# A change to a kernel

A Trainium2 kernel in raw Bass. Each change is traced through the code before it is run; then its result is given, and at the end why.

## The inputs

From the reference program:

~~~python
D_MODEL = 1024
BATCH = 1
SEQ = 512
DEPTH = 1
DEC_BATCH = 1
DEC_SEQ = 64
PAST_LEN = 256
CHUNK = 64
GLA_HEADS = 4
GLA_DK = 64
GLA_DV = 128
GLA_LOWRANK = 16
GLA_TAU = 16.0
GLA_BLOCK = 16
ATT_HEADS = 8
ATT_KV_HEADS = 2
ATT_HD = 64
IDX_HEADS = 4
IDX_DIM = 64
TOPK_MAX = 256
D_FF = 2816
EPS = 1e-6
GLA_QK = GLA_HEADS * GLA_DK
GLA_V = GLA_HEADS * GLA_DV
ATT_Q = ATT_HEADS * ATT_HD
ATT_KV = ATT_KV_HEADS * ATT_HD
MIX_WIDTH = GLA_V + ATT_Q
IN_WIDTH = 2 * GLA_QK + GLA_V + GLA_LOWRANK + GLA_V + ATT_Q + 2 * ATT_KV + IDX_HEADS * IDX_DIM + IDX_DIM + IDX_HEADS
kernel_name = 'hybrid_gla_dsa_macaron_stream_step'
_drawn_inputs = setup_inputs
def setup_inputs(seed: int = 0) -> dict:
    key = jax.random.key(seed)
    ks = iter(jax.random.split(key, 40))
    f32 = jnp.float32
    def nrm(shape, scale):
        return jax.random.normal(next(ks), shape, f32) * scale
    def gain(shape):
        return 1.0 + 0.02 * jax.random.normal(next(ks), shape, f32)
    D = D_MODEL
    return {
        'x_prompt': nrm((BATCH, SEQ, D), 1.0),
        'x_sample': nrm((DEC_BATCH, DEC_SEQ, D), 1.0),
        'c_prompt': nrm((BATCH, D), 1.0),
        'c_sample': nrm((DEC_BATCH, D), 1.0),
        'cache_k': nrm((DEPTH, DEC_BATCH, PAST_LEN, ATT_KV_HEADS, ATT_HD), 1.0),
        'cache_v': nrm((DEPTH, DEC_BATCH, PAST_LEN, ATT_KV_HEADS, ATT_HD), 1.0),
        'cache_idx_k': nrm((DEPTH, DEC_BATCH, PAST_LEN, IDX_DIM), 1.0),
        'state_gla': nrm((DEPTH, DEC_BATCH, GLA_HEADS, GLA_DK, GLA_DV), 0.5),
        'w_ada': nrm((DEPTH, D, 9 * D), 0.5 * D ** -0.5),
        'b_ada': nrm((DEPTH, 9 * D), 0.02),
        'g_ffn1': gain((DEPTH, D)),
        'w1_gate': nrm((DEPTH, D, D_FF), D ** -0.5),
        'w1_up': nrm((DEPTH, D, D_FF), D ** -0.5),
        'w1_down': nrm((DEPTH, D_FF, D), D_FF ** -0.5),
        'g_mix': gain((DEPTH, D)),
        'w_in': nrm((DEPTH, D, IN_WIDTH), D ** -0.5),
        'w_a2': nrm((DEPTH, GLA_LOWRANK, GLA_QK), GLA_LOWRANK ** -0.5),
        'b_a': nrm((DEPTH, GLA_QK), 0.1),
        'g_gla': gain((DEPTH, GLA_DV)),
        'g_q': gain((DEPTH, ATT_HD)),
        'g_k': gain((DEPTH, ATT_HD)),
        'w_out': nrm((DEPTH, MIX_WIDTH, D), MIX_WIDTH ** -0.5),
        'g_ffn2': gain((DEPTH, D)),
        'w2_gate': nrm((DEPTH, D, D_FF), D ** -0.5),
        'w2_up': nrm((DEPTH, D, D_FF), D ** -0.5),
        'w2_down': nrm((DEPTH, D_FF, D), D_FF ** -0.5),
        'g_out': gain((DEPTH, D)),
    }
def setup_inputs(seed=0):
    import zlib
    import numpy as np
    out = dict(_drawn_inputs(seed))
    spreads = {}
    factors = {'cache_k': 23.844,
     'state_gla': 3.783,
     'g_ffn1': 8.0,
     'g_gla': 179.603,
     'g_q': 200.0,
     'g_k': 25.048,
     'g_ffn2': 22.531,
     'g_out': 21.742,
     'cache_v': 8.0,
     'cache_idx_k': 6.005}
    for name, (base, spread) in spreads.items():
        noise = np.random.default_rng([zlib.crc32(name.encode()), seed]).standard_normal(out[name].shape)
        drawn = base * np.exp(spread * noise) if base else spread * noise
        out[name] = __import__('jax').numpy.asarray(drawn.astype(out[name].dtype))
    for name, factor in factors.items():
        out[name] = (out[name] * factor).astype(out[name].dtype)
    return out
~~~

## The kernel

This version passes the check below. Parts that the changes do not touch are left out, as marked.

~~~python
from contextlib import ExitStack
import numpy as np
import concourse.bass as bass
from concourse import mybir
ALU = mybir.AluOpType
ACT = mybir.ActivationFunctionType
F32 = mybir.dt.float32
F32R = mybir.dt.float32r
I32 = mybir.dt.int32
P = 128
D = 1024
KD = D // P
DFF = 2816
NF = DFF // P
NPROMPT = 512
NSAMPLE = 64
T = NPROMPT + NSAMPLE
HALF = T // 2
PAST = 256
LSAMPLE = PAST + NSAMPLE
CREDIT = 2
SPARE = 2
GLA_HEADS, GLA_DK, GLA_DV, LOWRANK, GBLOCK = 4, 64, 128, 16, 16
TAU = 16.0
HEADS, KV_HEADS, HD = 8, 2, 64
PER_KV = HEADS // KV_HEADS
IDX_HEADS = 4
EPS = 1e-6
TOPK_PROMPT = min(256, NPROMPT // 4)
TOPK_SAMPLE = min(256, LSAMPLE // 4)
INADMISSIBLE = -3.0e38
TAKEN = -3.4e38
DROPPED = -1.0e30
IQ, IK, GA, AK, AV, AQ, GQ, GK, GV, GR = 0, 2, 3, 4, 5, 6, 10, 12, 14, 18
NZ = 22
START_PAIRS = KD // 2
NPAIR = (9 * KD - KD) // 2
BESIDE = NPAIR - START_PAIRS
MIXER_LOADS = 16 * 7
DOWN_PARTS = ((0, 6), (6, 5), (11, 6), (17, 5))
TILES = [(P * i, P, P * (i + 1), TOPK_PROMPT // 8) for i in range(4)] + [(NPROMPT, NSAMPLE, LSAMPLE, TOPK_SAMPLE // 8)]
SAMPLE = 4
CONST_AT = {}
# ... lines 44 to 46 left out
NCONST = sum(w for _, w in CONST_AT.values())
def program(nc, I, O):
    with ExitStack() as ctx:
        at = [-(-nc.sbuf_base // 64) * 64]
        def place(name, shape, dt=F32, offset=None):
            size = 4 * int(np.prod(shape[1:]))
            if offset is None:
                offset = at[0]
                at[0] += -(-size // 32) * 32
            return nc.alloc_sbuf_tensor_at(name, list(shape), dt, offset=offset)
# ... lines 57 to 98 left out
        iw = place("iw", [P, 4, 32])
        k_dec = place("k_dec", [P, 2, T])
        w_a2 = place("w_a2", [LOWRANK, 2 * P])
        small = place("small", [P, 8])
        etot = place("etot", [P, 2, T // GBLOCK])
        state_at = at[0]
        state = place("state", [P, 2, 9, 2 * GLA_DV])
        stats = place("stats", [P, 2, 4])
        top = place("top", [P, 4, 8])
        state_in = place("state_in", [P, 2, GLA_DV])
        assert at[0] <= nc.sbuf_usable_end
        after = at[0]
        at[0] = state_at
        decay = place("decay", [P, 2, T])
        exp_q = place("exp_q", [P, 2, T])
        exp_k = place("exp_k", [P, 2, T])
        exp_end = place("exp_end", [P, 2, T])
        assert at[0] <= after
        at[0] = h_at
        gla_square = place("gla_square", [P, GLA_HEADS, T])
        v_tok = place("v_tok", [P, 2, 4 * GLA_DV])
        k_tok = place("k_tok", [P, 2 * P])
        k_block = place("k_block", [P, 8, 2 * P])
        attn = place("attn", [P, 2, GLA_HEADS, P])
        assert at[0] <= g_at
        probs_t = place("probs_t", [P, 4, PER_KV, P], F32, offset=ada_at)
        def c(name, rows=P):
            a, w = CONST_AT[name]
            return const[0:rows, a:a + w]
# ... lines 128 to 134 left out
        acc = ctx.enter_context(nc.psum_tensor("acc", [P, 4, 512], F32))
        aux = ctx.enter_context(nc.psum_tensor("aux", [P, 4, 512], F32))
        def sem(name):
            return ctx.enter_context(nc.semaphore(name))
        def accumulator(b):
            return acc[:, 2 * b:2 * b + 2, 0:HALF]
        def wide(b):
            return aux[:, 2 * b:2 * b + 2, 0:HALF]
        def halves(ap):
            return ap.rearrange("p (a n) -> p a n", a=2)
# ... lines 145 to 149 left out
        rounded, split, used = sem("rounded"), sem("split"), sem("used")
# ... lines 151 to 158 left out
        z_ready, mix_rounded, mix_ready = sem("z_ready"), sem("mix_rounded"), sem("mix_ready")
# ... lines 160 to 164 left out
        qk_sq, qk_ss, qk_rms, qk_rstd, qk_wide, qk_ready = (
            sem(n) for n in ("qk_sq", "qk_ss", "qk_rms", "qk_rstd", "qk_wide", "qk_ready"))
        v_turned, v_ready = sem("v_turned"), sem("v_ready")
        tok_made, tok_ready, block_ready, attn_made, attn_ready, u_made, s_ready, inter_made, o_ready, s_first = (
            sem(n) for n in ("tok_made", "tok_ready", "block_ready", "attn_made", "attn_ready", "u_made",
                             "s_ready", "inter_made", "o_ready", "s_first"))
        o_within = sem("o_within")
        gla_sq, gla_ss, gla_rms, gla_rstd, gla_wide, gla_silu = (
            sem(n) for n in ("gla_sq", "gla_ss", "gla_rms", "gla_rstd", "gla_wide", "gla_silu"))
        s_made, s_biased, p_exp, p_ready, pT_made, pT_ready, pv_made, att_ready = (
            sem(n) for n in ("s_made", "s_biased", "p_exp", "p_ready", "pT_made", "pT_ready", "pv_made",
                             "att_ready"))
        y_ready = sem("y_ready")
        stored, y_stored = sem("stored"), [sem(f"y_stored{n}") for n in range(4)]
        act_step, vec_step = sem("act_step"), sem("vec_step")
        FFN1, DOWN1, Z0, WOUT, FFN2, DOWN2 = np.cumsum([0, 2 * NF, 4 * KD, NZ, KD, 2 * NF]).tolist()
        SLOTS = len(TILES) * HEADS
        STEPS = T // GBLOCK
        def gla_steps(m):
            return [2 * m, 2 * m + 1] if m < 4 else [m + 4] if m + 4 < STEPS + 3 else []
        def state_slot(n):
            return (n + n // (NPROMPT // GBLOCK)) % 9
        def first_free(n):
            return n - 7 + n // (NPROMPT // GBLOCK)
        block = ctx.enter_context(nc.Block())
        @block.sync
        def _(sp):
            def load(u, slot, source, nk=KD):
                sp.wait_ge(split, u + 1)
                sp.dma_start(raw[:, slot, 0:nk, :], source.rearrange("p (k n) -> p k n", k=nk)).then_inc(raw_in[slot], 16)
            def load_pair(p):
                sp.wait_ge(ada_used, p + SPARE)
                sp.dma_start(ada[:, :, :], I["w_ada_pairs"][p + START_PAIRS].rearrange("p (k n) -> p k n", k=KD)).then_inc(ada_in, 16)
            def load_ffn(n, first, down_first):
# ... lines 199 to 214 left out
            def load_units(n):
                sp.dma_start(ada_units[:, half * n:half * n + half, :, :],
                             I["w_ada_units"][:, half * n:half * n + half, :].rearrange("p m (k n) -> p m k n", k=KD)
                             ).then_inc(start_in[n], 16)
            def load_start_pairs(n):
                sp.dma_start(ada_pairs[:, 2 * n:2 * n + 2, :, :],
                             I["w_ada_pairs"][2 * n:2 * n + 2].rearrange("m p (k n) -> p m k n", k=KD)
                             ).then_inc(start_in[2 + n], 16)
# ... lines 223 to 228 left out
            with sp.Fori(0, 2) as i:
                for j in range(2):
                    load(i * 2 + (Z0 + j), j, I["w_in"][i * 2 + j])
                load_pair(i + (NF + KD // 2))
            sp.wait_ge(used, Z0 + CREDIT)
            for dst, name in ((const[:, :], "const"), (small[:, 0:6], "small"), (w_a2[:, :], "w_a2"),
                              (kT_sample[:, 0:PAST], "cache_kT"), (ikT_sample[:, 0:PAST], "cache_ikT"),
# ... lines 236 to 242 left out
            sp.wait_ge(v_ready, 2)
            sp.dma_start(O["ikT"], z[0:HD, IK, :]).then_inc(stored, 16)
            sp.dma_start(O["vT"], z[:, AV, :]).then_inc(stored, 16)
            sp.wait_ge(qk_ready, 5)
            sp.dma_start(O["kT"], z[:, AK, :]).then_inc(stored, 16)
            sp.wait_ge(s_ready, NPROMPT // GBLOCK)
            for r in range(2):
                rows = slice(GLA_DK * r, GLA_DK * (r + 1))
                sp.dma_start(O["state_prompt"][rows], state[rows, :, (NPROMPT // GBLOCK) % 9, GLA_DV * r:GLA_DV * (r + 1)]).then_inc(stored, 16)
            sp.wait_ge(s_ready, STEPS)
            for r in range(2):
                rows = slice(GLA_DK * r, GLA_DK * (r + 1))
                sp.dma_start(O["state_sample"][rows], state[rows, :, (STEPS + 1) % 9, GLA_DV * r:GLA_DV * (r + 1)]).then_inc(stored, 16)
            with sp.Fori(1, KD // 2) as i:
                for j in range(2):
                    load(i * 2 + (WOUT + j), j, I["w_out"][i * 2 + j])
            load_ffn(2, FFN2, DOWN2)
            for k in range(KD):
                sp.wait_ge(y_ready, k + 1)
                sp.dma_start(O["yT"][:, k, :], tmp_a[:, k % 2, :] if k % 4 < 2 else tmp_b[:, k % 2, :]).then_inc(y_stored[k % 4], 16)
            for n in range(4):
                sp.wait_ge(y_stored[n], 16 * KD // 4)
            sp.wait_ge(stored, 16 * 7)
        @block.gpsimd
        def _(pool):
            pool.sem_inc(split, CREDIT)
            pool.memset(ones[:, :], 1.0).then_inc(consts_ready, 1)
            pool.memset(eps[:, :], EPS).then_inc(consts_ready, 1)
            def low_half(u, slot, nk=KD):
                pool.wait_ge(rounded, u + 1)
                pool.tensor_tensor(w_lo[:, slot, 0:nk, :], raw[:, slot, 0:nk, :], w_hi[:, slot, 0:nk, :].bitcast(F32),
                                   ALU.subtract).then_inc(split, 1)
            def ahead(first, down_first, next_size):
                with pool.Fori(0, NF // 2 - 1) as i:
                    for s in range(4):
                        low_half(i * 4 + (first + 2 + s), s % 2)
                for s in range(4):
                    low_half(down_first - 2 + s, s % 2, KD if s < 2 else DOWN_PARTS[s % 2][1])
                with pool.Fori(0, KD // 2 - 1) as i:
                    for q in range(8):
                        low_half(i * 8 + (down_first + 2 + q), q % 2, DOWN_PARTS[q % 2][1])
                for q in range(6):
                    low_half(down_first + 4 * KD - 6 + q, q % 2, DOWN_PARTS[q % 2][1])
                for s in range(2 if next_size else 0):
                    low_half(down_first + 4 * KD + s, s, next_size)
            def paired(first, count):
                with pool.Fori(0, count // 2) as i:
                    for s in range(2):
                        low_half(i * 2 + (first + s), s)
            def scale_odd(n):
                pool.wait_ge(rstd_ready, n + 1)
                for k in range(1, KD, 2):
                    if k > 1:
                        pool.wait_ge(shifted, KD * n + k - 1)
                    pool.tensor_tensor(tmp_a[:, 1, :], x[:, k, :], rstd[:, :], ALU.mult).then_inc(scaled_odd, 1)
            for s in range(2):
                low_half(s, s)
            scale_odd(0)
            ahead(FFN1, DOWN1, KD)
            scale_odd(1)
            paired(Z0 + 2, NZ)
            pool.wait_ge(mixer_in, MIXER_LOADS)
            for i, (t0, nt, _, _) in enumerate(TILES):
                for half in range(nt // (4 * GBLOCK)):
                    blocks = slice(4 * half, 4 * half + 4)
                    pool.wait_ge(tok_ready, i + 1)
                    if i:
                        pool.wait_ge(u_made, 8 * i - 4 + 4 * half)
                    pool.tensor_tensor(
                        k_block[0:nt, blocks, :],
                        k_tok[0:nt, :].rearrange("p (o n) -> p o n", o=1).to_broadcast([nt, 4, 2 * P]),
                        c("block", nt)[:, blocks].rearrange("p (n o) -> p n o", o=1).to_broadcast([nt, 4, 2 * P]),
                        ALU.mult).then_inc(block_ready, 1)
            paired(WOUT + 2, KD)
            scale_odd(2)
            ahead(FFN2, DOWN2, 0)
        @block.scalar
        def _(act):
            steps = [0]
            for s in (z_ready, silu_ready):
                act.sem_inc(s, SPARE)
            def settle(ins):
                steps[0] += 1
                ins.then_inc(act_step, 1)
                act.wait_ge(act_step, steps[0])
            def round_unit(n, u, slot, nk=KD):
                act.wait_ge(raw_in[slot], n)
                act.wait_ge(used, u + 1)
                act.activation(w_hi[:, slot, 0:nk, :], raw[:, slot, 0:nk, :], ACT.Copy).then_inc(rounded, 1)
            def round_next(u, slot, nk=KD):
                round_unit(16 * (u // 2 + 1), u, slot, nk)
            def norm(n, shift_at):
                act.wait_ge(ss_ready, n + 1)
                act.activation(halves(rstd[:, :]), aux[:, 0:2, 0:HALF], ACT.Sqrt, bias=eps[:, :], scale=1.0 / D).then_inc(rms_ready, 1)
                act.wait_ge(mod_ready, 1 + n)
                for k in range(KD):
                    act.wait_ge(scaled_odd if k % 2 else scaled_even, KD // 2 * n + k // 2 + 1)
                    if KD * n + k >= 2:
                        act.wait_ge(h_ready, KD * n + k - 1)
                    for s, cols in enumerate((slice(0, NPROMPT), slice(NPROMPT, T))):
                        ins = act.activation(tmp_b[:, k % 2, cols], tmp_a[:, k % 2, cols], ACT.Identity,
                                             bias=mod[:, shift_at + k, s:s + 1], scale=scale[:, k, s:s + 1])
                    ins.then_inc(shifted, 1)
                    if k % 2:
                        act.wait_ge(shifted, KD * n + k + 1)
                        act.activation(h_hi[:, k, :], tmp_b[:, 1, :], ACT.Copy).then_inc(h_rounded, 1)
            def ffn(n, first, down_first, next_size):
                done = NF * (n - 1)
                def silu(f):
                    act.wait_ge(used, f * 2 + (first + 1 + CREDIT))
                    act.wait_ge(g_full, f + (done + SPARE))
                    act.activation(halves(tmp_a[:, 0, :]), accumulator(0), ACT.Silu).then_inc(silu_ready, 1)
                act.preload_act_table(ACT.Silu)
                with act.Fori(0, NF // 2 - 1) as i:
                    for s in range(4):
                        round_unit(i * 32 + (8 * first + 16 * (s // 2) + 32), i * 4 + (first + 2 + s), s % 2)
                        if s % 2 == 0:
                            silu(i * 2 + s // 2)
                for s in range(4):
                    round_next(down_first - 2 + s, s % 2, KD if s < 2 else DOWN_PARTS[s % 2][1])
                    if s % 2 == 0:
                        silu(NF - 2 + s // 2)
                with act.Fori(0, KD // 2 - 1) as i:
                    for q in range(8):
                        round_unit(i * 64 + (8 * down_first + 16 * (q // 2) + 32), i * 8 + (down_first + 2 + q), q % 2,
                                   DOWN_PARTS[q % 2][1])
                for q in range(6):
                    round_next(down_first + 4 * KD - 6 + q, q % 2, DOWN_PARTS[q % 2][1])
                for s in range(2 if next_size else 0):
                    round_next(down_first + 4 * KD + s, s, next_size)
# ... lines 373 to 385 left out
            def z_pair(i):
                for j in range(2):
                    round_unit(i * 16 + (8 * Z0 + 32), i * 2 + (Z0 + 2 + j), j)
                    act.wait_ge(used, i * 2 + (Z0 + j + 1 + CREDIT))
                    act.activation(halves(z[:, bass.ds(i * 2 + j, 1), :].rearrange("p o n -> p (o n)")), accumulator(j),
                                   ACT.Copy).then_inc(z_ready, 1)
# ... lines 392 to 419 left out
            act.activation(exp_k[:, :, :], decay[:, :, :], ACT.Exp, scale=-1.0 / TAU).then_inc(exp_ready, 1)
            act.activation(etot[:, :, :], decay[:, :, GBLOCK - 1:T:GBLOCK], ACT.Exp, scale=1.0 / TAU).then_inc(exp_ready, 1)
            z_pair(4)
            act.wait_ge(decay_ready, 2)
            settle(act.activation(exp_end[:, :, :], exp_end[:, :, :], ACT.Exp, scale=1.0 / TAU))
            act.sem_inc(exp_ready, 1)
            act.wait_ge(v_turned, 1)
            act.activation(v_prompt[:, :, :], aux[:, 0, :].rearrange("p (i n) -> p i n", i=4), ACT.Copy).then_inc(v_ready, 1)
            act.activation(v_sample[0:NSAMPLE, 2, :], aux[0:NSAMPLE, 1, 0:P], ACT.Copy).then_inc(v_ready, 1)
            z_pair(5)
            act.wait_ge(qk_ss, 5)
            act.activation(halves(rstd[0:10, :]), aux[0:10, 2:4, 0:HALF], ACT.Sqrt, bias=eps[0:10, :],
                           scale=1.0 / HD).then_inc(qk_rms, 1)
            with act.Fori(6, NZ // 2) as i:
                z_pair(i)
            act.wait_ge(z_ready, NZ + SPARE)
            act.activation(z[:, GR:GR + 4, :], z[:, GR:GR + 4, :], ACT.Silu).then_inc(gla_silu, 1)
            def turned_tile(i):
                _, nt, _, _ = TILES[i]
                act.wait_ge(tok_made, i + 1)
                if i >= 2:
                    act.wait_ge(inter_made, 8 * (i - 1))
                if i:
                    act.wait_ge(block_ready, 2 * i)
                act.activation(v_tok[0:nt, i % 2, :], acc[0:nt, 0, :], ACT.Copy)
                act.activation(k_tok[0:nt, :], acc[0:nt, 1, 0:2 * P], ACT.Copy).then_inc(tok_ready, 1)
            def gla_out(i):
                t0, nt, _, _ = TILES[i]
                act.wait_ge(inter_made, min(8 * (i + 1), STEPS))
                for r in range(2):
                    ins = act.activation(z[:, GV + r:GV + 4:2, t0:t0 + nt],
                                         acc[:, 2 + r, 0:2 * P].rearrange("p (h n) -> p h n", h=2)[:, :, 0:nt], ACT.Copy)
                ins.then_inc(o_ready, 1)
            def gla_step(n):
                i, b = n // 8, n % 8
                if b == 2 and 1 <= i <= SAMPLE:
                    gla_out(i - 1)
                if b == 4 and i < SAMPLE:
                    turned_tile(i + 1)
                if n == STEPS + 2:
                    gla_out(SAMPLE)
            def turned(m):
# ... lines 462 to 468 left out
                if rest:
                    act.activation(probs_t[0:rest, full, r, 0:nq], src[0:rest, full, 0:nq], ACT.Copy)
                act.activation(probs_t[:, 0:full, r, 0:nq], src[:, 0:full, 0:nq], ACT.Copy).then_inc(pT_ready, 1)
            def gathered(g):
                ti, kv = g // KV_HEADS, g % KV_HEADS
                t0, nq, _, _ = TILES[ti]
                rows = slice(HD * kv, HD * kv + HD)
                act.wait_ge(pv_made, g + 1)
                act.activation(z[rows, AQ:AQ + 4, t0:t0 + nq],
                               aux[rows, 2, :].rearrange("p (r q) -> p r q", r=4)[:, :, 0:nq], ACT.Copy).then_inc(att_ready, 1)
            turned_tile(0)
            for m in range(SLOTS + 1):
                for n in gla_steps(m):
                    gla_step(n)
                if m == SLOTS - 4:
                    act.wait_ge(gla_ss, 1)
                    act.activation(halves(rstd[0:4, :]), acc[0:4, 0:2, 0:HALF], ACT.Sqrt, bias=eps[0:4, :],
                                   scale=1.0 / GLA_DV).then_inc(gla_rms, 1)
                if m < SLOTS:
                    _, nq, nk, _ = TILES[m // HEADS]
# ... lines 489 to 496 left out
            for k in range(KD):
                if k < 4:
                    act.wait_ge(gla_in_ready, 2 + 2 * GLA_HEADS)
                source = z[:, GV + k, :] if k < 4 else z[:, AQ + k - 4, :]
                act.activation(h_hi[:, k, :], source, ACT.Copy).then_inc(mix_rounded, 1)
            with act.Fori(0, KD // 2) as i:
                for s in range(2):
# ... lines 504 to 506 left out
            act.wait_ge(ss_ready, 4)
            act.activation(halves(rstd[:, :]), aux[:, 0:2, 0:HALF], ACT.Sqrt, bias=eps[:, :], scale=1.0 / D).then_inc(rms_ready, 1)
        @block.tensor
        def _(pe):
# ... lines 511 to 522 left out
            def mean_square(n):
                pe.wait_ge(sumsq_ready, [8, 16, 24, 32][n])
                for half in range(2):
                    ins = pe.matmul(aux[:, half, 0:HALF], ones[:, :], sumsq[:, HALF * half:HALF * (half + 1)],
                                    start=True, stop=True)
                ins.then_inc(ss_ready, 1)
            def pair_sums(p):
                pe.wait_ge(ada_step, p * 16 + 16)
                pe.wait_ge(ada_kept, p + SPARE)
                for s in range(2):
                    for m in range(2):
                        ins = pe.matmul(aux[:, 3, 2 * m + s:2 * m + s + 1], ada_acc[:, s, P * m:P * m + P], ones[:, 0:1],
                                        start=True, stop=True)
                ins.then_inc(ada_sum, 1)
            def ffn(n, first, down_first):
                done = NF * (n - 1)
                def hidden(f, arrives=None):
                    pe.wait_ge(silu_ready, f + (done + SPARE))
                    product(f * 2 + first, 0, 0, h_hi, h_lo, range(KD), arrives=arrives)
                    pe.wait_ge(g_full, f + (done + SPARE))
                    product(f * 2 + (first + 1), 1, 1, h_hi, h_lo, range(KD))
                    if n == 1:
                        pair_sums(f)
                hidden(0, (h_ready, 2 * KD * (n - 1)))
                hidden(1)
                with pe.Fori(1, NF // 2) as i:
                    for s in range(2):
                        hidden(i * 2 + s)
                pe.wait_ge(g_ready, NF * n + SPARE)
                with pe.Fori(0, KD // 2) as i:
                    for j in range(2):
                        pe.wait_ge(x_added, i * 2 + (2 * KD * (n - 1) + j - 1 + SPARE))
                        for q, (k0, nk) in enumerate(DOWN_PARTS):
                            product(i * 8 + (down_first + 4 * j + q), q % 2, j, g_hi, g_lo, range(k0, k0 + nk),
                                    q == 0, q == 3)
                    if n == 1:
                        pair_sums(i + NF)
                mean_square(2 * n - 1)
# ... lines 561 to 578 left out
            def z_pair(i, arrives=None):
                for j in range(2):
                    pe.wait_ge(z_ready, i * 2 + (j - 1 + SPARE))
                    product(i * 2 + (Z0 + j), j, j, h_hi, h_lo, range(KD), arrives=arrives if j == 0 else None)
# ... lines 583 to 646 left out
            def tile_scores(i):
                t0, nt, _, _ = TILES[i]
                pe.wait_ge(tok_ready, i + 1)
                for h in range(GLA_HEADS):
                    rows = slice(GLA_DK * (h % 2), GLA_DK * (h % 2) + GLA_DK)
                    ins = pe.matmul(acc[0:nt, h % 2, P * (h // 2):P * (h // 2) + nt], k_dec[rows, h // 2, t0:t0 + nt],
                                    z[rows, GQ + h // 2, t0:t0 + nt], start=True, stop=True)
                ins.then_inc(attn_made, 1)
            def addition(n):
                i, b = n // 8, n % 8
                _, nt, _, _ = TILES[i]
                pe.wait_ge(block_ready, 2 * i + b // 4 + 1)
                if n:
                    pe.wait_ge(s_ready, n)
                for j in range(2):
                    ins = pe.matmul(aux[:, 3, 256 * j:256 * j + 256], k_block[0:nt, b, P * j:P * j + P],
                                    v_tok[0:nt, i % 2, 256 * j:256 * j + 256], start=True, stop=True)
                ins.then_inc(u_made, 1)
            def within(i):
                _, nt, _, _ = TILES[i]
                pe.wait_ge(attn_ready, i + 1)
                if i:
                    pe.wait_ge(o_ready, i)
                for h in range(GLA_HEADS):
                    at_h = P * (h // 2)
                    ins = pe.matmul(acc[:, 2 + h % 2, at_h:at_h + nt], v_tok[0:nt, i % 2, P * h:P * h + P],
                                    attn[0:nt, i % 2, h, 0:nt], start=(h < 2), stop=False, skip_group_check=True)
                if nt < P:
                    ins.then_inc(o_within, 1)
                    pe.wait_ge(o_within, 1)
            def from_state(n):
                i, b = n // 8, n % 8
                t0 = TILES[i][0] + GBLOCK * b
                if n % (NPROMPT // GBLOCK) == 0:
                    pe.wait_ge(s_first, 1 + n // (NPROMPT // GBLOCK))
                else:
                    pe.wait_ge(s_ready, n)
                for h in range(GLA_HEADS):
                    r = h % 2
                    rows = slice(GLA_DK * r, GLA_DK * r + GLA_DK)
                    at_h = P * (h // 2) + GBLOCK * b
                    ins = pe.matmul(acc[:, 2 + r, at_h:at_h + GBLOCK],
                                    state[rows, h // 2, state_slot(n), GLA_DV * r:GLA_DV * (r + 1)],
                                    z[rows, GQ + h // 2, t0:t0 + GBLOCK],
                                    start=False, stop=(b == 7 or n == STEPS - 1), skip_group_check=True)
                ins.then_inc(inter_made, 1)
            def gla_addition(n):
                if n < STEPS:
                    addition(n)
            def gla_step(n):
                i, b = n // 8, n % 8
                if b == 2 and n < STEPS:
                    within(i)
                if 2 <= n < STEPS + 2:
                    from_state(n - 2)
                if b == 3 and i < SAMPLE:
                    turn_tile(i + 1)
                if b == 6 and i < SAMPLE:
                    tile_scores(i + 1)
            def gla_mean_square():
                for h in range(GLA_HEADS):
                    pe.wait_ge(gla_sq, h + 1)
                    for half in range(2):
                        ins = pe.matmul(acc[0:4, half, 0:HALF], gla_sum[:, h, :],
                                        gla_square[:, h, HALF * half:HALF * (half + 1)], start=(h == 0), stop=(h == 3))
                ins.then_inc(gla_ss, 1)
            def gla_spread_out(h):
                pe.wait_ge(gla_rstd, 1)
                if h >= 2:
                    pe.wait_ge(gla_in_ready, 2 + 2 * (h - 2) + 1)
                for half in range(2):
                    ins = pe.matmul(acc[:, 2 * (h % 2) + half, 0:HALF], gla_spread[0:4, h, :],
                                    rstd[0:4, HALF * half:HALF * (half + 1)], start=True, stop=True)
                ins.then_inc(gla_wide, 1)
# ... lines 721 to 752 left out
            def head_scores(m):
                ti, kv, r = m // HEADS, m % HEADS // PER_KV, m % PER_KV
                t0, nq, nk, _ = TILES[ti]
                rows = slice(HD * kv, HD * kv + HD)
                if m:
                    pe.wait_ge(s_biased, m)
                keys = kT_sample[rows, :] if ti == SAMPLE else z[rows, AK, 0:nk]
                pe.matmul(aux[0:nq, 0, 0:nk], z[rows, AQ + r, t0:t0 + nq], keys, start=True, stop=True).then_inc(s_made, 1)
# ... lines 761 to 790 left out
        def _(vec):
# ... lines 792 to 794 left out
            def mark(ins):
                steps[0] += 1
                ins.then_inc(vec_step, 1)
                return steps[0]
            def settle(ins):
                vec.wait_ge(vec_step, mark(ins))
            def modulate(n, scale_at, gate_at):
                wide = gains[:, n, :].rearrange("p (k o) -> p k o", o=1).to_broadcast([P, KD, 2])
                settle(vec.tensor_scalar(scale[:, :, :], mod[:, scale_at:scale_at + KD, :], 1.0, None, ALU.add))
                vec.tensor_tensor(scale[:, :, :], scale[:, :, :], wide, ALU.mult).then_inc(mod_ready, 1)
            def out_gate(gate_at, factor):
                settle(vec.tensor_scalar(gate[:, :, :], mod[:, gate_at:gate_at + KD, :], factor, None, ALU.mult))
            def norm(n):
                vec.wait_ge(rms_ready, n + 1)
                vec.reciprocal(rstd[:, :], rstd[:, :]).then_inc(rstd_ready, 1)
                vec.wait_ge(rstd_ready, n + 1)
                def scale_even(k):
                    vec.tensor_tensor(tmp_a[:, 0, :], x[:, k, :], rstd[:, :], ALU.mult).then_inc(scaled_even, 1)
                scale_even(0)
                for k in range(KD):
                    if k % 2 == 0:
                        vec.wait_ge(shifted, KD * n + k + 1)
                        rounded_h = mark(vec.tensor_copy(h_hi[:, k, :], tmp_b[:, 0, :]))
                        if k + 2 < KD:
                            scale_even(k + 2)
                        vec.wait_ge(vec_step, rounded_h)
                    else:
                        vec.wait_ge(h_rounded, KD // 2 * n + k // 2 + 1)
                    vec.tensor_tensor(h_lo[:, k, :], tmp_b[:, k % 2, :], h_hi[:, k, :].bitcast(F32),
                                      ALU.subtract).then_inc(h_ready, 1)
# ... lines 825 to 838 left out
            def keep_pair(p):
                vec.wait_ge(ada_sum, p + 1)
                vec.tensor_tensor(mod[:, bass.ds(p * 2 + 2 * KD, 2), :], aux[:, 3, 0:4].rearrange("p (m s) -> p m s", m=2),
                                  b_ada[:, bass.ds(p * 2 + 2 * KD, 2)].rearrange("p (m o) -> p m o", o=1).to_broadcast([P, 2, 2]),
                                  ALU.add).then_inc(ada_kept, 1)
            def add_out(d, b, count, made):
                vec.wait_ge(used, made)
                a = accumulator(b)
                for lo, hi, s, last in ((0, HALF, 0, 0), (HALF, NPROMPT, 0, 0), (NPROMPT, T, 1, 1)):
                    part = a[:, lo // HALF, lo % HALF:lo % HALF + hi - lo]
                    xs = x[:, bass.ds(d, 1), lo:hi].rearrange("p o n -> p (o n)")
                    gs = gate[:, bass.ds(d, 1), s:s + 1].rearrange("p o n -> p (o n)")
                    ins = vec.scalar_tensor_tensor(xs, part, gs, xs, ALU.mult, ALU.add)
                    if last:
                        ins.then_inc(x_added, 1)
                    else:
                        ins.then_inc(x_part, 1)
                vec.wait_ge(x_added, count + (1 + SPARE))
                vec.wait_ge(x_part, count * 2 + 2)
                xs = x[:, bass.ds(d, 1), :].rearrange("p o n -> p (o n)")
                vec.tensor_tensor(tmp_b[:, b, :], xs, xs, ALU.mult).then_inc(square_made, 1)
                vec.wait_ge(square_made, count + 1)
                vec.wait_ge(sumsq_ready, count + KD)
                vec.tensor_tensor(sumsq[:, :], sumsq[:, :], tmp_b[:, b, :], ALU.add).then_inc(sumsq_ready, 1)
            def zero_sumsq():
                settle(vec.memset(sumsq[:, :], 0.0))
            def ffn(n, added):
                down_first = DOWN1 if n == 1 else DOWN2
                done = NF * (n - 1)
                def hidden(f):
                    if n == 1:
                        pair(f)
                    vec.wait_ge(silu_ready, f + (done + 1) + SPARE)
                    vec.wait_ge(used, f * 2 + ((FFN1 if n == 1 else FFN2) + 2 + CREDIT))
                    vec.wait_ge(g_ready, f + done + SPARE)
                    vec.tensor_tensor(halves(tmp_a[:, 1, :]), halves(tmp_a[:, 0, :]), accumulator(1), ALU.mult).then_inc(g_full, 1)
                    vec.wait_ge(g_full, f + (done + 1) + SPARE)
                    hi = g_hi[:, bass.ds(f, 1), :].rearrange("p o n -> p (o n)")
                    lo = g_lo[:, bass.ds(f, 1), :].rearrange("p o n -> p (o n)")
                    vec.tensor_copy(hi, tmp_a[:, 1, :]).then_inc(g_rounded, 1)
                    vec.wait_ge(g_rounded, f + (done + 1))
                    vec.tensor_tensor(lo, tmp_a[:, 1, :], hi.bitcast(F32), ALU.subtract).then_inc(g_ready, 1)
                    if n == 1:
                        keep_pair(f)
                with vec.Fori(0, NF // 2) as i:
                    for s in range(2):
                        hidden(i * 2 + s)
                if n == 1:
                    vec.wait_ge(ada_kept, NF + SPARE)
                out_gate(2 * KD if n == 1 else 8 * KD, 0.5)
                zero_sumsq()
                with vec.Fori(0, KD // 2) as i:
                    if n == 1:
                        pair(i + NF)
                    for j in range(2):
                        add_out(i * 2 + j, j, i * 2 + (added + j), i * 8 + (down_first + 4 * j + 4 + CREDIT))
                    if n == 1:
                        keep_pair(i + NF)
# ... lines 897 to 1005 left out
            vec.wait_ge(exp_ready, 4)
            vec.wait_ge(z_ready, GV + SPARE)
            for j in range(2):
                mark(vec.scalar_tensor_tensor(z[:, GQ + j, :], z[:, GQ + j, :], GLA_DK ** -0.5, exp_q[:, j, :], ALU.mult, ALU.mult))
                mark(vec.tensor_tensor(k_dec[:, j, :], z[:, GK + j, :], exp_k[:, j, :], ALU.mult))
                vec.wait_ge(vec_step, steps[0])
                vec.tensor_tensor(z[:, GK + j, :], z[:, GK + j, :], exp_end[:, j, :], ALU.mult).then_inc(gla_in_ready, 1)
            vec.wait_ge(gla_in_ready, 2)
            mark(vec.memset(state[:, :, 0, :], 0.0))
            vec.wait_ge(vec_step, steps[0])
            vec.sem_inc(s_first, 1)
            top_rounds(rounds_s + 3, rounds_p, (0, 1, 2), 4 * rounds_s + 9)
            vec.wait_ge(top_taken, 4 * rounds_s + 3 * (rounds_p - rounds_s) + SPARE)
            for n in range(4):
                _, nq, nk, _ = TILES[1 + n]
                mark(vec.tensor_scalar(score[0:nq, n, 0:nk], score[0:nq, n, 0:nk], 0.5 * (INADMISSIBLE + TAKEN), DROPPED,
                                       ALU.is_gt, ALU.mult))
            vec.wait_ge(vec_step, steps[0])
            def tile_mask(i):
                _, nt, _, _ = TILES[i]
# ... lines 1026 to 1030 left out
                    ins = vec.copy_predicated(attn[0:nt, i % 2, r:4:2, 0:nt], mask,
                                              acc[0:nt, r, 0:2 * P].rearrange("p (h n) -> p h n", h=2)[:, :, 0:nt])
                ins.then_inc(attn_ready, 1)
            def new_state(n):
                if n == NPROMPT // GBLOCK:
                    vec.wait_ge(inter_made, first_free(n))
                    for r in range(2):
                        rows = slice(GLA_DK * r, GLA_DK * (r + 1))
                        mark(vec.tensor_copy(state[rows, :, state_slot(n), GLA_DV * r:GLA_DV * (r + 1)], state_in[rows, :, :]))
                    vec.wait_ge(vec_step, steps[0])
                    vec.sem_inc(s_first, 1)
                elif n:
                    vec.wait_ge(s_ready, n)
                vec.wait_ge(u_made, n + 1)
                if first_free(n) > 0:
                    vec.wait_ge(inter_made, first_free(n))
                old, new = state_slot(n), (state_slot(n) + 1) % 9
                for j in range(2):
                    ins = vec.scalar_tensor_tensor(state[:, j, new, :], state[:, j, old, :], etot[:, j, n:n + 1],
                                                   aux[:, 3, 256 * j:256 * j + 256], ALU.mult, ALU.add)
                ins.then_inc(s_ready, 1)
            def gla_step(n):
                if n < STEPS:
                    new_state(n)
                if n % 8 == 7 and n // 8 < SAMPLE:
                    tile_mask(n // 8 + 1)
            def gla_squares():
                vec.wait_ge(o_ready, len(TILES))
                for h in range(GLA_HEADS):
                    vec.tensor_tensor(gla_square[:, h, :], z[:, GV + h, :], z[:, GV + h, :], ALU.mult).then_inc(gla_sq, 1)
            def gla_finish(h):
                vec.wait_ge(gla_wide, h + 1)
                vec.wait_ge(gla_silu, 1)
                vec.scalar_tensor_tensor(halves(z[:, GV + h, :]), halves(z[:, GV + h, :]), gain_gla,
                                         accumulator(h % 2), ALU.mult, ALU.mult).then_inc(gla_in_ready, 1)
                vec.wait_ge(gla_in_ready, 2 + 2 * h + 1)
                vec.tensor_tensor(z[:, GV + h, :], z[:, GV + h, :], z[:, GR + h, :], ALU.mult).then_inc(gla_in_ready, 1)
            def scaled_probs(m):
                _, nq, _, _ = TILES[m // HEADS]
                nk = TILES[m // HEADS][2]
                vec.wait_ge(p_exp, m + 1)
                settle(vec.reciprocal(stats[0:nq, m % 2, 3:4], stats[0:nq, m % 2, 2:3]))
                vec.tensor_scalar(tmp_a[0:nq, m % 2, 0:nk], tmp_a[0:nq, m % 2, 0:nk], stats[0:nq, m % 2, 3:4], None,
                                  ALU.mult).then_inc(p_ready, 1)
            vec.wait_ge(z_ready, NZ + SPARE)
            settle(vec.memset(attn[:, :, :, :], 0.0))
            tile_mask(0)
            def slanted_bias(m):
                ti = m // HEADS
                _, nq, nk, _ = TILES[ti]
                first_dist = 384 - (P * ti if ti != SAMPLE else PAST)
                dist = c("dist", nq)[:, first_dist:first_dist + nk]
                dropped = bias0[0:nq, 0:nk] if ti == 0 else score[0:nq, ti - 1, 0:nk]
                return mark(vec.scalar_tensor_tensor(tmp_b[0:nq, m % 2, 0:nk], dist, -(2.0 ** -(m % HEADS + 1)), dropped,
                                                     ALU.mult, ALU.add))
            slanted = slanted_bias(0)
            for m in range(SLOTS + 1):
                if m < SLOTS:
                    _, nq, nk, _ = TILES[m // HEADS]
                    vec.wait_ge(vec_step, slanted)
                    vec.wait_ge(s_made, m + 1)
                    if m >= 2:
                        vec.wait_ge(pT_made, m - 1)
                    settle(vec.tensor_tensor_reduce(tmp_a[0:nq, m % 2, 0:nk], aux[0:nq, 0, 0:nk], tmp_b[0:nq, m % 2, 0:nk],
                                                    1.0, TAKEN, ALU.add, ALU.max, stats[0:nq, m % 2, 0:1]))
                    vec.tensor_scalar(stats[0:nq, m % 2, 1:2], stats[0:nq, m % 2, 0:1], -1.0, None, ALU.mult).then_inc(s_biased, 1)
                if m:
                    scaled_probs(m - 1)
# ... lines 1099 to 1118 left out
            zero_sumsq()
            with vec.Fori(0, KD // 2) as i:
                for j in range(2):
                    add_out(i * 2 + j, j, i * 2 + (KD + j), i * 2 + (WOUT + j + 1 + CREDIT))
            modulate(2, 7 * KD, None)
            norm(2)
            vec.wait_ge(stored, 16 * 7)
            ffn(2, 2 * KD)
            vec.wait_ge(rms_ready, 4)
            settle(vec.reciprocal(rstd[:, :], rstd[:, :]))
            for k in range(KD):
                if k >= 4:
                    vec.wait_ge(y_stored[k % 4], 16 * (k // 4))
                y = (tmp_a if k % 4 < 2 else tmp_b)[:, k % 2, :]
                vec.scalar_tensor_tensor(y, x[:, k, :], gains[:, 3, k:k + 1], rstd[:, :], ALU.mult, ALU.mult).then_inc(y_ready, 1)
def constants():
    p = np.arange(P)
    out = np.zeros((P, NCONST), np.float32)
    def put(name, value, rows=P):
        a, w = CONST_AT[name]
        out[0:rows, a:a + w] = np.asarray(value, np.float32).reshape(rows, w)
# ... lines 1140 to 1142 left out
    put("carry", np.tile(np.arange(T) % GBLOCK != 0, (P, 1)))
# ... lines 1144 to 1154 left out
INPUTS = {
# ... lines 1156 to 1161 left out
OUTPUTS = {"yT": (P, KD, T), "kT": (P, T), "vT": (P, T), "ikT": (HD, T), "state_prompt": (P, 2, GLA_DV),
           "state_sample": (P, 2, GLA_DV)}
def laid_out(v):
    v = {n: np.asarray(a) for n, a in v.items()}
    def units(w):
        k, n = w.shape
        return w.reshape(k // P, P, n // P, P).transpose(2, 1, 0, 3).reshape(n // P, P, k)
    def by_partition(a):
        return a.reshape(-1, P).T
# ... lines 1171 to 1178 left out
    out["small"] = np.stack([np.tile(v["g_q"][0], 2), np.tile(v["g_k"][0], 2), v["g_gla"][0],
# ... lines 1180 to 1202 left out
def kernel(**inputs):
# ... lines 1204 to 1206 left out
    given = {n: nc.dram_tensor(f"{n}_in", shape, F32, kind="ExternalInput").ap() for n, shape in INPUTS.items()}
    made = {n: nc.dram_tensor(f"{n}_out", shape, F32, kind="ExternalOutput").ap() for n, shape in OUTPUTS.items()}
# ... lines 1209 to 1219 left out
~~~

## The check

Each version is built for the chip and then run in the instruction-level simulator with its race detector on. The run must end, and the outputs must be finite and agree with the reference within bounds. A version can fail by a data race, a semaphore race, a deadlock, NaN or inf, wrong values, a read of memory that it has not written, or a refusal by the build. The simulator fills memory that was never written with NaN and refuses most reads of bytes that still belong to an earlier tile.

## Change 1, to the kernel above

~~~diff
--- before.py
+++ after.py
@@ -102,7 +102,8 @@
         small = place("small", [P, 8])
         etot = place("etot", [P, 2, T // GBLOCK])
         state_at = at[0]
-        state = place("state", [P, 2, 9, 2 * GLA_DV])
+        state = place("state", [P, 2, 9, GLA_DV])
+        gate_parts = place("gate_parts", [P, 8 * T - 2 * 9 * GLA_DV])
         stats = place("stats", [P, 2, 4])
         top = place("top", [P, 4, 8])
         state_in = place("state_in", [P, 2, GLA_DV])
@@ -115,7 +116,7 @@
         exp_end = place("exp_end", [P, 2, T])
         assert at[0] <= after
         at[0] = h_at
-        gla_square = place("gla_square", [P, GLA_HEADS, T])
+        q_half = place("q_half", [P, 2, 2, T])
         v_tok = place("v_tok", [P, 2, 4 * GLA_DV])
         k_tok = place("k_tok", [P, 2 * P])
         k_block = place("k_block", [P, 8, 2 * P])
@@ -168,7 +169,7 @@
         tok_made, tok_ready, block_ready, attn_made, attn_ready, u_made, s_ready, inter_made, o_ready, s_first = (
             sem(n) for n in ("tok_made", "tok_ready", "block_ready", "attn_made", "attn_ready", "u_made",
                              "s_ready", "inter_made", "o_ready", "s_first"))
-        o_within = sem("o_within")
+        o_within, q_zero, q_apart = sem("o_within"), sem("q_zero"), sem("q_apart")
         gla_sq, gla_ss, gla_rms, gla_rstd, gla_wide, gla_silu = (
             sem(n) for n in ("gla_sq", "gla_ss", "gla_rms", "gla_rstd", "gla_wide", "gla_silu"))
         s_made, s_biased, p_exp, p_ready, pT_made, pT_ready, pv_made, att_ready = (
@@ -246,13 +247,9 @@
             sp.wait_ge(qk_ready, 5)
             sp.dma_start(O["kT"], z[:, AK, :]).then_inc(stored, 16)
             sp.wait_ge(s_ready, NPROMPT // GBLOCK)
-            for r in range(2):
-                rows = slice(GLA_DK * r, GLA_DK * (r + 1))
-                sp.dma_start(O["state_prompt"][rows], state[rows, :, (NPROMPT // GBLOCK) % 9, GLA_DV * r:GLA_DV * (r + 1)]).then_inc(stored, 16)
+            sp.dma_start(O["state_prompt"], state[:, :, (NPROMPT // GBLOCK) % 9, :]).then_inc(stored, 16)
             sp.wait_ge(s_ready, STEPS)
-            for r in range(2):
-                rows = slice(GLA_DK * r, GLA_DK * (r + 1))
-                sp.dma_start(O["state_sample"][rows], state[rows, :, (STEPS + 1) % 9, GLA_DV * r:GLA_DV * (r + 1)]).then_inc(stored, 16)
+            sp.dma_start(O["state_sample"], state[:, :, (STEPS + 1) % 9, :]).then_inc(stored, 16)
             with sp.Fori(1, KD // 2) as i:
                 for j in range(2):
                     load(i * 2 + (WOUT + j), j, I["w_out"][i * 2 + j])
@@ -262,7 +259,7 @@
                 sp.dma_start(O["yT"][:, k, :], tmp_a[:, k % 2, :] if k % 4 < 2 else tmp_b[:, k % 2, :]).then_inc(y_stored[k % 4], 16)
             for n in range(4):
                 sp.wait_ge(y_stored[n], 16 * KD // 4)
-            sp.wait_ge(stored, 16 * 7)
+            sp.wait_ge(stored, 16 * 5)
         @block.gpsimd
         def _(pool):
             pool.sem_inc(split, CREDIT)
@@ -301,6 +298,14 @@
             ahead(FFN1, DOWN1, KD)
             scale_odd(1)
             paired(Z0 + 2, NZ)
+            pool.wait_ge(z_ready, NZ + SPARE)
+            pool.wait_ge(split, WOUT + 2 + CREDIT)
+            for r in range(2):
+                if r:
+                    pool.wait_ge(q_zero, 1)
+                rows = slice(GLA_DK * (1 - r), GLA_DK * (2 - r))
+                pool.memset(q_half[rows, :, r, :], 0.0).then_inc(q_zero, 1)
+            pool.wait_ge(q_zero, 2)
             pool.wait_ge(mixer_in, MIXER_LOADS)
             for i, (t0, nt, _, _) in enumerate(TILES):
                 for half in range(nt // (4 * GBLOCK)):
@@ -446,9 +451,9 @@
             def gla_out(i):
                 t0, nt, _, _ = TILES[i]
                 act.wait_ge(inter_made, min(8 * (i + 1), STEPS))
-                for r in range(2):
-                    ins = act.activation(z[:, GV + r:GV + 4:2, t0:t0 + nt],
-                                         acc[:, 2 + r, 0:2 * P].rearrange("p (h n) -> p h n", h=2)[:, :, 0:nt], ACT.Copy)
+                for j in range(2):
+                    ins = act.activation(z[:, GV + 2 * j:GV + 2 * j + 2, t0:t0 + nt],
+                                         acc[:, 2 + j, 0:2 * P].rearrange("p (h n) -> p h n", h=2)[:, :, 0:nt], ACT.Copy)
                 ins.then_inc(o_ready, 1)
             def gla_step(n):
                 i, b = n // 8, n % 8
@@ -477,6 +482,9 @@
                 act.activation(z[rows, AQ:AQ + 4, t0:t0 + nq],
                                aux[rows, 2, :].rearrange("p (r q) -> p r q", r=4)[:, :, 0:nq], ACT.Copy).then_inc(att_ready, 1)
             turned_tile(0)
+            for r in range(2):
+                rows = slice(GLA_DK * r, GLA_DK * (r + 1))
+                act.activation(q_half[rows, :, r, :], z[rows, GQ:GQ + 2, :], ACT.Copy).then_inc(q_apart, 1)
             for m in range(SLOTS + 1):
                 for n in gla_steps(m):
                     gla_step(n)
@@ -658,9 +666,10 @@
                 pe.wait_ge(block_ready, 2 * i + b // 4 + 1)
                 if n:
                     pe.wait_ge(s_ready, n)
-                for j in range(2):
-                    ins = pe.matmul(aux[:, 3, 256 * j:256 * j + 256], k_block[0:nt, b, P * j:P * j + P],
-                                    v_tok[0:nt, i % 2, 256 * j:256 * j + 256], start=True, stop=True)
+                for h in range(GLA_HEADS):
+                    rows = slice(GLA_DK * (h % 2), GLA_DK * (h % 2) + GLA_DK)
+                    ins = pe.matmul(aux[rows, 3, P * (h // 2):P * (h // 2) + P], k_block[0:nt, b, GLA_DK * h:GLA_DK * (h + 1)],
+                                    v_tok[0:nt, i % 2, P * h:P * h + P], start=True, stop=True)
                 ins.then_inc(u_made, 1)
             def within(i):
                 _, nt, _, _ = TILES[i]
@@ -668,9 +677,9 @@
                 if i:
                     pe.wait_ge(o_ready, i)
                 for h in range(GLA_HEADS):
-                    at_h = P * (h // 2)
-                    ins = pe.matmul(acc[:, 2 + h % 2, at_h:at_h + nt], v_tok[0:nt, i % 2, P * h:P * h + P],
-                                    attn[0:nt, i % 2, h, 0:nt], start=(h < 2), stop=False, skip_group_check=True)
+                    at_h = P * (h % 2)
+                    ins = pe.matmul(acc[:, 2 + h // 2, at_h:at_h + nt], v_tok[0:nt, i % 2, P * h:P * h + P],
+                                    attn[0:nt, i % 2, h, 0:nt], start=(h % 2 == 0), stop=False, skip_group_check=True)
                 if nt < P:
                     ins.then_inc(o_within, 1)
                     pe.wait_ge(o_within, 1)
@@ -681,13 +690,11 @@
                     pe.wait_ge(s_first, 1 + n // (NPROMPT // GBLOCK))
                 else:
                     pe.wait_ge(s_ready, n)
-                for h in range(GLA_HEADS):
-                    r = h % 2
-                    rows = slice(GLA_DK * r, GLA_DK * r + GLA_DK)
-                    at_h = P * (h // 2) + GBLOCK * b
-                    ins = pe.matmul(acc[:, 2 + r, at_h:at_h + GBLOCK],
-                                    state[rows, h // 2, state_slot(n), GLA_DV * r:GLA_DV * (r + 1)],
-                                    z[rows, GQ + h // 2, t0:t0 + GBLOCK],
+                pe.wait_ge(q_zero, 2)
+                pe.wait_ge(q_apart, 2)
+                for j in range(2):
+                    out = acc[:, 2 + j, 0:2 * P].rearrange("p (r t) -> p r t", r=2)[:, :, GBLOCK * b:GBLOCK * (b + 1)]
+                    ins = pe.matmul(out, state[:, j, state_slot(n), :], q_half[:, j, :, t0:t0 + GBLOCK],
                                     start=False, stop=(b == 7 or n == STEPS - 1), skip_group_check=True)
                 ins.then_inc(inter_made, 1)
             def gla_addition(n):
@@ -708,7 +715,7 @@
                     pe.wait_ge(gla_sq, h + 1)
                     for half in range(2):
                         ins = pe.matmul(acc[0:4, half, 0:HALF], gla_sum[:, h, :],
-                                        gla_square[:, h, HALF * half:HALF * (half + 1)], start=(h == 0), stop=(h == 3))
+                                        q_half[:, h // 2, h % 2, HALF * half:HALF * (half + 1)], start=(h == 0), stop=(h == 3))
                 ins.then_inc(gla_ss, 1)
             def gla_spread_out(h):
                 pe.wait_ge(gla_rstd, 1)
@@ -1034,10 +1041,7 @@
             def new_state(n):
                 if n == NPROMPT // GBLOCK:
                     vec.wait_ge(inter_made, first_free(n))
-                    for r in range(2):
-                        rows = slice(GLA_DK * r, GLA_DK * (r + 1))
-                        mark(vec.tensor_copy(state[rows, :, state_slot(n), GLA_DV * r:GLA_DV * (r + 1)], state_in[rows, :, :]))
-                    vec.wait_ge(vec_step, steps[0])
+                    settle(vec.tensor_copy(state[:, :, state_slot(n), :], state_in[:, :, :]))
                     vec.sem_inc(s_first, 1)
                 elif n:
                     vec.wait_ge(s_ready, n)
@@ -1047,7 +1051,7 @@
                 old, new = state_slot(n), (state_slot(n) + 1) % 9
                 for j in range(2):
                     ins = vec.scalar_tensor_tensor(state[:, j, new, :], state[:, j, old, :], etot[:, j, n:n + 1],
-                                                   aux[:, 3, 256 * j:256 * j + 256], ALU.mult, ALU.add)
+                                                   aux[:, 3, P * j:P * j + P], ALU.mult, ALU.add)
                 ins.then_inc(s_ready, 1)
             def gla_step(n):
                 if n < STEPS:
@@ -1057,7 +1061,7 @@
             def gla_squares():
                 vec.wait_ge(o_ready, len(TILES))
                 for h in range(GLA_HEADS):
-                    vec.tensor_tensor(gla_square[:, h, :], z[:, GV + h, :], z[:, GV + h, :], ALU.mult).then_inc(gla_sq, 1)
+                    vec.tensor_tensor(q_half[:, h // 2, h % 2, :], z[:, GV + h, :], z[:, GV + h, :], ALU.mult).then_inc(gla_sq, 1)
             def gla_finish(h):
                 vec.wait_ge(gla_wide, h + 1)
                 vec.wait_ge(gla_silu, 1)
@@ -1122,7 +1126,7 @@
                     add_out(i * 2 + j, j, i * 2 + (KD + j), i * 2 + (WOUT + j + 1 + CREDIT))
             modulate(2, 7 * KD, None)
             norm(2)
-            vec.wait_ge(stored, 16 * 7)
+            vec.wait_ge(stored, 16 * 5)
             ffn(2, 2 * KD)
             vec.wait_ge(rms_ready, 4)
             settle(vec.reciprocal(rstd[:, :], rstd[:, :]))
~~~

### Trace

1. The hunks, in order.
   - `state` shrinks from [P,2,9,256] to [P,2,9,128], and `gate_parts` [P, 8T-2304] follows it.
   - `gla_square` becomes `q_half` [P,2,2,T] at `h_at`.
   - Semaphores `q_zero` and `q_apart` are added.
   - The state stores go from four DMAs to two, and the `stored` waits from 16*7 to 16*5 (sync and vector).
   - Pool gains waits and two memsets of `q_half`.
   - `gla_out` reads banks `acc` 2+j into adjacent z units.
   - ScalarE copies GQ into `q_half`.
   - `addition` becomes four M=64 matmuls into `aux` bank 3.
   - `within` and `from_state` regroup by head pair.
   - The mean square and `gla_squares` use `q_half`.
   - `new_state` copies and reads 128 columns.

2. Space and aliasing. Old `state` was 2*9*256 = 4608 floats per partition. Now 2*9*128 = 2304, plus 8*576-2304 = 2304, again 4608. The four overlays `decay`, `exp_q`, `exp_k`, `exp_end` take 4*1152 = 4608, so `assert at[0] <= after` holds and `stats` does not move. `gate_parts` has no reader. `q_half` is 4T floats, as `gla_square` was, so `v_tok` and later buffers stay put.

3. Does the new `state` overwrite live exponentials? It covers `decay` and `exp_q`. The slot 0 memset touches floats 0-127 and 1152-1279. Vector has passed `vec.wait_ge(exp_ready, 4)`, which covers ScalarE's reads of `decay`. The `exp_q` multiplies are marked and met by `vec.wait_ge(vec_step, steps[0])`. Closed.

4. State stores. New slot for n=31 is (31+0+1)%9 = 5 after the modulo, equal to 32%9 = 5. For n=35, `state_slot` is 36%9 = 0, new is 1, equal to 37%9. Slot 5 is not rewritten by n=32..35, whose new slots are 7, 8, 0, 1. The source shape [P,2,128] equals `OUTPUTS`. Stores counted on `stored` are ikT, vT, kT and two states: 80 = 16*5, and both printed waits have it.

5. Can Pool stall? After `paired(Z0 + 2, NZ)` the last unit is WOUT+1, so `split` reaches WOUT+2+CREDIT by Pool's own work, exactly the wait. `z_ready` reaches NZ+SPARE after ScalarE's 22 copies, which need products whose low halves Pool has already issued. The mixer loads shown wait on `used`, not on later Pool work. No cycle.

6. Do the memsets hit bytes still read? `q_half` lies where `h_hi` starts. Readers are the z products; ScalarE copies each result after `used` and then increments `z_ready`, so all 22 copies imply all products ended. The subtracts that read `h_hi` precede `h_ready`, which those products waited for. Lines 57 to 98 and the body of `weigh` are left out, so any other overlay there cannot be judged.

7. Who writes `q_half`? Pool r=0 zeroes rows 64-127 at index 0; r=1 zeroes rows 0-63 at index 1. ScalarE r=0 writes rows 0-63 index 0; r=1 rows 64-127 index 1. Together these cover every byte once. ScalarE has itself passed `act.wait_ge(z_ready, NZ + SPARE)`, so its write also follows the products.

8. Does ScalarE read the scaled GQ? Vector's GQ multiplies are waited for through `vec_step` before each GK write that increments `gla_in_ready`. ScalarE copies after `turned_tile(0)`, which waits `tok_made` >= 1. `turn_tile` is left out; `k_tok` receives both GK units, whose last writes carry `gla_in_ready`. The printed `tile_scores(0)` reads z GQ on PE with only `tok_ready`, so the ordering of that read also rests on the unseen turning code. Printed lines show no gap, though this link is not fully visible.

9. New waits on PE. `from_state(0)` runs at step 2 and waits `q_zero` >= 2 and `q_apart` >= 2. Each semaphore has one incrementing engine and a final value of 2. ScalarE issues its copies before its m loop and they need nothing from `from_state`. No deadlock and no ambiguous wait.

10. `addition`. h=0: rows 0-63, columns 0-127; h=1: rows 64-127, same columns; h=2 and 3: columns 128-255. `k_block` columns 64h match z unit h//2, rows 64*(h%2). Each is a complete group, so h=2's `start` clearing bits over the bank costs nothing: the Trainium skill (PSUM) says bits are cleared, not data. Are concurrent column tiles in one bank a collision? That page allows different column tiles on disjoint partitions; the row tile is the same for all four. Start partition 64 is a legal column tile. Vector then reads `aux[:, 3, P*j:P*j+P]`, all 128 partitions written, gated by `u_made` on the last matmul; the next addition waits `s_ready`.

11. `within` and `from_state`. h=0 starts bank 2 at column 0; h=1 without start writes columns 128 on, where bits are clear, so it overwrites. h=2 and 3 do the same in bank 3. With nt=64 columns 0-63 and 128-191 are written. `from_state` writes columns 16b and 128+16b, shape [128,2,16], matching `q_half[:, j, :, t0:t0+16]`. The zero half of each `q_half` column selects head 2j+r from the 128-row state, so it adds to the right head; both operands are finite. Middle trip n=12: b=4, columns 64-79 and 192-207, slot 3. Last n=35: b=3, t0=560, slot 0. The sample's K=64 matmuls are fenced by `o_within` before K=128 ones.

12. `gla_out`: bank 2+j, two heads, to z units GV+2j and GV+2j+1, consistent with step 11. `within(i)` waits `o_ready` i, so PE does not write the banks while ScalarE reads them.

13. `new_state(32)` copies the whole slot 6 from `state_in`, settled before `s_first` 2. Reuse by `first_free` is unchanged: writing n's new slot needs `from_state` of nine states earlier. At n=8, new slot 0 needs `inter_made` >= 1. Closed.

14. Reuse of `q_half` as squares. `vec.wait_ge(o_ready, len(TILES))` follows `gla_out(4)`, which waits `inter_made` >= 36, so every PE read has ended, and PE had waited for both initial writers. The mean square indexes h//2, h%2 as the writes do.

15. Operand legality: Pool memsets are SBUF only, ScalarE copies keep their partitions, and the matmul output stays within one bank. The 3-D output steps partitions in dim 0 only.

16. No fault appears on the printed lines. The riskiest access is the early write of `q_half` over the old `h_hi`, closed by `pool.wait_ge(z_ready, NZ + SPARE)`; residual doubt lies in the hidden overlays and `turn_tile`. The forecast is a pass.

Verdict before the run: it passes the check (chance of passing: 86 in 100).

### Result

The version passed the check.

## Why change 1 passed

A near version failed with a semaphore race:

~~~text
SemaphoreRace: Pool (I-599) waits for semaphore $176 q_apart >= 1, which can be met by Activation (I-1217) (incremented it to 1) and also by Pool (I-597) (incremented it to 3): on hardware the wait may pass after either.
~~~

From that version to this one:

~~~diff
--- before.py
+++ after.py
@@ -170,5 +170,5 @@
             sem(n) for n in ("tok_made", "tok_ready", "block_ready", "attn_made", "attn_ready", "u_made",
                              "s_ready", "inter_made", "o_ready", "s_first"))
-        o_within, q_apart = sem("o_within"), sem("q_apart")
+        o_within, q_zero, q_apart = sem("o_within"), sem("q_zero"), sem("q_apart")
         gla_sq, gla_ss, gla_rms, gla_rstd, gla_wide, gla_silu = (
             sem(n) for n in ("gla_sq", "gla_ss", "gla_rms", "gla_rstd", "gla_wide", "gla_silu"))
@@ -303,8 +303,8 @@
             for r in range(2):
                 if r:
-                    pool.wait_ge(q_apart, 1)
+                    pool.wait_ge(q_zero, 1)
                 rows = slice(GLA_DK * (1 - r), GLA_DK * (2 - r))
-                pool.memset(q_half[rows, :, r, :], 0.0).then_inc(q_apart, 1)
-            pool.wait_ge(q_apart, 2)
+                pool.memset(q_half[rows, :, r, :], 0.0).then_inc(q_zero, 1)
+            pool.wait_ge(q_zero, 2)
             pool.wait_ge(mixer_in, MIXER_LOADS)
             for i, (t0, nt, _, _) in enumerate(TILES):
@@ -691,5 +691,6 @@
                 else:
                     pe.wait_ge(s_ready, n)
-                pe.wait_ge(q_apart, 4)
+                pe.wait_ge(q_zero, 2)
+                pe.wait_ge(q_apart, 2)
                 for j in range(2):
                     out = acc[:, 2 + j, 0:2 * P].rearrange("p (r t) -> p r t", r=2)[:, :, GBLOCK * b:GBLOCK * (b + 1)]
~~~

The easiest place to break was the counting of the two halves of `q_half`. Pool zeroes one pair of row blocks and ScalarE copies GQ into the other, and nothing orders the two engines against each other.

In the near version both engines incremented `q_apart`. Pool's wait for 1 after its first memset could be met by that memset or by ScalarE's copy. The message says this: `Pool (I-599) waits for semaphore $176 q_apart >= 1`, met by Activation I-1217 (to 1) and also by Pool I-597 (to 3). I-597 is likely the first memset and I-1217 the first copy. The PE wait for 4 needed all four increments, so it was not the named wait.

Here `pool.memset(q_half[rows, :, r, :], 0.0).then_inc(q_zero, 1)` is the only increment of `q_zero`, and ScalarE alone increments `q_apart`. Each of Pool's waits, for 1 and for 2, therefore has one source. PE needs both `pe.wait_ge(q_zero, 2)` and `pe.wait_ge(q_apart, 2)` before it reads `q_half`.

The deciding rule, that a wait races with an increment it did not count when that increment could also meet it and is ordered neither after the wait nor after the increments it counted, fits the message. Whether the near version's fault would harm a chip is not run.

The trace in hindsight. Step 9 decided it: "Each semaphore has one incrementing engine and a final value of 2" is the property whose absence the near version's message reports. Steps 7, 11 and 14 close the coverage of `q_half`, the head grouping and its reuse for squares. Step 6 leans on left-out lines for what lies at `h_at`, and step 8 on `turn_tile` for the order of the GQ read. The pass settles both doubts for the simulator, not for the chip.

To carry over. When two unordered engines fill parts of one buffer, check each intermediate wait on their semaphores: if either engine's increment could meet it, and the increment it does not count is ordered neither after the wait nor after those it counts, the checker calls it a race, even where a final wait for the full sum is sound.
